# Three-branch gated attention with merge, output projection and layer normalization

A Trainium2 kernel in Tile, and a series of changes to it. Each change is traced through the code, then its result is given.

The kernel projects the input into queries, keys, values and gates, spills them to DRAM, and runs attention branches "a", "c" and "b" as units with a front, a mid and a back part. TensorE writes scores, transposes and products into eight PSUM banks split among tags `s`, `tr` and `pv`, while VectorE, ScalarE and GpSimd do the softmax, and VectorE and ScalarE the evacuations. Branch projections are queued in `fill` as steps and traced between units or output blocks; each multiplies split operands with `mm3`, gates the product and merges it into a running sum, kept in DRAM between branches. At the end `block_out` projects eight blocks of 128 tokens, adds the scaled input and normalizes, and `leave` stores. SBUF tiles come from tags such as `g` (`NG` = 23) and `h` (`NH` = 30), and order comes from tracked dependencies and from the order of first writes within a tag.

## The kernel

This version passes the check below. Parts that the changes do not touch are left out, as marked.

~~~python
from contextlib import ExitStack
import numpy as np
import concourse.bass as bass
import concourse.tile as tile
from concourse import mybir
from concourse._compat import with_exitstack
F32 = mybir.dt.float32
F32R = mybir.dt.float32r
AF = mybir.ActivationFunctionType
OP = mybir.AluOpType
PSUM = bass.MemoryType.PSUM
P = 128
S = 1024
D = 1024
KT = 8
NB = 8
BIG = 1.0e30
INIT = 3.0e38
ALPHA = 2.0 ** 0.25
EPS = 1e-5
SEL_W, CMP_W = 1024, 120
TILES = {}
# ... lines 23 to 41 left out
NT = _n
def _columns():
# ... lines 44 to 49 left out
    for key, n in TILES.items():
# ... lines 51 to 56 left out
        elif key[0] == "mg":
            cols[n] = at["mg"] + 1024 * key[1] + 128 * key[2] + i
        else:
            cols[n] = at[key[0]] + np.where(i < 64, 64 * key[1] + i, 64 * (key[1] + 4) + i - 64)
    return cols, at["bgate"] + np.arange(24)
def _constants():
    f = np.float32
    p = np.arange(P)[:, None]
    u = np.arange(SEL_W)[None, :]
    d = p + 896 - u
    sel = np.where(d >= 0, d, BIG).astype(f)
    v = np.arange(P)[None, :]
    far = np.where(v > p, p + 512 - v, BIG).astype(f)
    u = np.arange(CMP_W)[None, :]
    d = p - 16 * (u - 56) - 31
    cmp_ = np.where(d >= 0, d, BIG).astype(f)
    i, r = p % 32, p // 32
    v = np.arange(256)[None, :]
    d = i + 224 - v
    g1 = np.where((d >= 0) & (d <= 128), 4 * d, BIG).astype(f)
    g2 = np.where((d >= 0) & (d <= 512) & (d % 4 == 0), 4 * d, BIG).astype(f)
    d = 4 * i + r + 128 - v
    g0 = np.where((d >= 0) & (d <= 128), d, BIG).astype(f)
    d = p + 128 - v
    c = np.where((d >= 0) & (d <= 127), d, BIG).astype(f)
    ident = np.eye(P, dtype=f)
    rows = (p >= 31).astype(f)
    summ = ((np.arange(P)[:, None] % 32) == np.arange(24)[None, :]).astype(f)
    return np.concatenate([ident, rows, summ, sel, far, cmp_, g1, g2, g0, c], axis=1)
C_ID, C_ROW, C_SUM, C_SEL = 0, 128, 129, 153
C_A = C_SEL + SEL_W + P + CMP_W
C_C = C_A + 768
C_ALL = C_C + 256
B_STRIP = SEL_W + P + CMP_W
NG, NH, NE, NPS = 23, 30, 6, 4
LAG_MID, LAG_BACK = 3.0, 1.5
NWOP = 18
AHEAD = 2
NPR = 3
C_FIRST, B_FIRST = (0, 0), (5, 3)
A_FILL = {(0, 0): 1, (0, 2): 2, (0, 3): 3, (0, 4): 3, (0, 5): 1, (0, 6): 1, (0, 7): 1, (3, 5): 1}
T_FILL = ((0, 1), (0, 1), (1, 1), (1, 1))
TAP = None
def tap(name, ap):
    if TAP is not None:
        TAP(name, ap)
@with_exitstack
def trunk(ctx: ExitStack, tc: tile.TileContext, xt, x, w, wg, bt, bg, w1, w2, pos, sinks, wbr, wout,
          lng, lnb, const, out):
    nc = tc.nc
    a_slope = [float(2.0 ** (-8.0 * (i + 1) / 24)) for i in range(24)]
    b_slope = [float(2.0 ** -(i + 1)) for i in range(8)]
    cpool = ctx.enter_context(tc.tile_pool(name="cpool", bufs=1))
    dpsum = tc.tile_pool(name="psum", bufs=8, space=PSUM)
    psum = dpsum.__enter__()
    dram = ctx.enter_context(tc.tile_pool(name="dram", bufs=1, space=bass.MemoryType.DRAM))
    ident = cpool.tile([P, P], F32, name="ident")
    btile = cpool.tile([P, NT], F32, name="btile")
    sink = cpool.tile([P, 8], F32, name="sink")
    nsink = cpool.tile([P, 8], F32, name="nsink")
    gts = cpool.tile([P, 8, 24], F32, name="gts")
    rowm = cpool.tile([P, 1], F32, name="rowm")
    ydram = {}
    hdram = {}
    def load(dst, src):
        nc.sync.dma_start(out=dst, in_=src)
    def store(dst, src):
        nc.sync.dma_start(out=dst, in_=src)
    free = {"act": 0.0, "dve": 0.0, "pool": 0.0, "now": 0.0}
    def busy(e, us):
        free[e] = max(free[e], free["now"]) + us
    def pick(**us):
        e = min(us, key=lambda k: max(free[k], free["now"]) + us[k])
        busy(e, us[e])
        return e
    def width(ap):
        return int(np.prod(ap.shape[1:])) / 1000.0
    def evac_copy(o, i):
        n = width(i)
        if pick(act=0.05 + 0.84 * n, dve=0.07 + 1.04 * n) == "act":
            nc.scalar.copy(o, i)
        else:
            nc.vector.tensor_copy(o, i)
    def high(o, i):
        n = width(i)
        if pick(act=0.1 + 0.84 * n, dve=0.07 + 0.53 * n) == "act":
            nc.scalar.copy(o, i)
        else:
            nc.vector.tensor_copy(o, i)
    def combine(op, o, a, b):
        n = width(a)
        e = nc.gpsimd if pick(dve=0.07 + 1.04 * n, pool=0.1 + 2.2 * n) == "pool" else nc.vector
        e.tensor_tensor(o, a, b, op=op)
    def split(o_hi, o_lo, i):
        high(o_hi, i)
        combine(OP.subtract, o_lo, i, o_hi.bitcast(F32))
    def mm3(ps, hi, lo, mh, ml, first, last):
        n = len(mh)
        for k in range(n):
            h, l = hi[:, k * P:(k + 1) * P], lo[:, k * P:(k + 1) * P]
            nc.tensor.matmul(ps, h, mh[k], start=(first and k == 0), stop=False, skip_group_check=True)
            nc.tensor.matmul(ps, h, ml[k], start=False, stop=False, skip_group_check=True)
            nc.tensor.matmul(ps, l, mh[k], start=False, stop=(last and k == n - 1), skip_group_check=True)
    XOPS = ("b21", "t4", "b22", "t3", "t1", "t2", "b11")
    dpool = tc.tile_pool(name="dpool", bufs=2)
    dp = dpool.__enter__()
    xh, xl = {}, {}
    for o in XOPS:
        xh[o] = [dp.tile([P, 512], F32R, name=f"xh_{o}{j}", bufs=1) for j in range(4)]
        xl[o] = [dp.tile([P, 512], F32R, name=f"xl_{o}{j}", bufs=1) for j in range(4)]
    wgt = dp.tile([P, KT, 32], F32, tag="raw", name="wgt", bufs=2)
    load(wgt, wg)
    gsum = [psum.tile([P, 512], F32, tag="ps", name=f"gs{h}") for h in range(2)]
    for j in range(4):
        r1 = dp.tile([P, S], F32, tag="out", name=f"xr1{j}", bufs=5)
        r2 = dp.tile([P, S], F32, tag="out", name=f"xr2{j}", bufs=5)
# ... lines 173 to 181 left out
        for o in ("t1", "t2", "t3", "t4"):
            v[o] = dp.tile([P, 512], F32, tag="st", name=f"x{o}{j}", bufs=4)
        def xsplit(o, j=j, v=v):
            nc.scalar.copy(xh[o][j], v[o])
            nc.vector.tensor_sub(xl[o][j], v[o], xh[o][j].bitcast(F32))
# ... lines 187 to 198 left out
    def small_setup():
        load(ident, const[:, C_ID:C_ID + P])
        load(rowm, const[:, C_ROW:C_ROW + 1])
        load(sink, sinks.to_broadcast([P, 8]))
        nc.vector.tensor_scalar(nsink, sink, -1.0, None, op0=OP.mult)
    def gates_b():
        selm = dp.tile([P, 24], F32, tag="sel", name="selm", bufs=1)
        load(selm, const[:, C_SUM:C_SUM + 24])
        bgb = dp.tile([P, 24], F32, tag="sel2", name="bgb", bufs=1)
        load(bgb, bg.to_broadcast([P, 24]))
        gx = dp.tile([P, S], F32, tag="out", name="gx", bufs=5)
        for h in range(2):
            nc.scalar.copy(gx[:, h * 512:(h + 1) * 512], gsum[h])
        gp = psum.tile([P, 8, 24], F32, tag="ps", name="gp")
# ... lines 213 to 219 left out
    def stack(key, o):
        hi = [dp.tile([P, S], F32R, tag="out", name="hi", bufs=5) for s in range(2)]
        half_ = [(slice(0, 64), slice(64, 128)), (slice(64, 128), slice(0, 64))]
        if key[0] == "aq":
            def view(t):
                return t.rearrange("p (b i r) -> p b r i", b=8, r=4)
# ... lines 226 to 236 left out
        lo = [o.bitcast(F32R), dp.tile([P, S], F32R, tag="out", name="lo", bufs=5)]
# ... lines 238 to 245 left out
    def dense_pair(k1, k2, queue):
        n1, n2 = TILES[k1], TILES[k2]
        raw = dp.tile([P, 2, 1024], F32, tag="raw", name=f"w{n1}", bufs=2)
# ... lines 249 to 257 left out
        for o in ("s1", "s2", "s3", "s4"):
            v[o] = dp.tile([P, 512], F32, tag="st", name=f"{o}_{n1}", bufs=4)
        hi, lo = {}, {}
        def split(o):
            hi[o] = dp.tile([P, 512], F32R, tag="wop", name=f"h{o}_{n1}", bufs=NWOP)
            lo[o] = dp.tile([P, 512], F32R, tag="wop", name=f"l{o}_{n1}", bufs=NWOP)
            nc.scalar.copy(hi[o], v[o])
            nc.gpsimd.tensor_sub(lo[o], v[o], hi[o].bitcast(F32))
# ... lines 266 to 272 left out
        ps = [psum.tile([P, 512], F32, tag="ps", name=f"dn{n1}_{i}") for i in range(5)]
        tm = {o: dp.tile([P, 512], F32, tag="tm", name=f"{o}{n1}", bufs=6) for o in ("c1", "c2", "c5", "c3")}
        def prod(i, a, b, first, last):
            mm3(ps[i], hi[a], lo[a], xh[b], xl[b], first, last)
        o1 = dp.tile([P, S], F32, tag="out", name=f"o{n1}", bufs=5)
        o2 = dp.tile([P, S], F32, tag="out", name=f"o{n2}", bufs=5)
        def half(o, h, key, src):
            r = fold(key)
            if r > 1:
                return (o.rearrange("p (r c) -> p c r", r=r)[:, h * 512 // r:(h + 1) * 512 // r],
                        src.rearrange("p (c r) -> p c r", r=r))
            return o[:, h * 512:(h + 1) * 512], src
# ... lines 285 to 303 left out
        for k, o in ((k1, o1), (k2, o2)):
            if k[0] in ("bq", "cq") or k in ("bsk", "bwk", "ck") or k[0] in ("aq", "ak") and k[2] == 0:
                parts = stack(k, o)
                hdram[k] = [dram.tile([P, S], F32, name=f"h{TILES[k]}_{i}") for i in range(len(parts))]
# ... lines 308 to 310 left out
            if k[0] == "av" or k in ("bsv", "bwv", "cv"):
                v_ = dp.tile([P, 8, P], F32, tag="out", name="vt", bufs=5)
# ... lines 313 to 316 left out
            elif k[0] in ("ag", "bg", "cg"):
                t_ = dp.tile([P, S], F32, tag="out", name="gt", bufs=5)
# ... lines 319 to 321 left out
            hdram[k] = dram.tile([P, S], F32, name=f"h{TILES[k]}")
            queue.dma_start(out=hdram[k], in_=o)
    def fold(key):
        if key in ("bck", "bcv"):
            return 2
        return 4 if key[0] in ("aq", "ak", "av") and key[2] > 0 else 1
    def to_tokens(vt, v):
        for h in range(2):
            tp = psum.tile([P, 4, P], F32, tag="ps", name="tv")
            for j in range(4):
                nc.tensor.transpose(tp[:, j], vt[:, (4 * h + j) * P:(4 * h + j + 1) * P], ident)
            evac_copy(v[:, 4 * h:4 * h + 4], tp)
    kc = [cpool.tile([P, 64], F32R, name=f"kc{i}") for i in range(4)]
    vc = cpool.tile([63, 2, 64], F32, name="vc")
    btq = cpool.tile([P, NT], F32, name="btq")
# ... lines 337 to 352 left out
    dpsum.__exit__(None, None, None)
    dpool.__exit__(None, None, None)
    pools = {}
    def pool(name, **kw):
        pools[name] = tc.tile_pool(name=name, reuse_waits="tile", **kw)
        return pools[name].__enter__()
    def close(name):
        pools.pop(name).__exit__(None, None, None)
    psum = pool("apsum", bufs=2, space=PSUM)
    ap = pool("ab", bufs=2)
    def slot(name, dt=F32, shape=(P, 1024)):
        return ap.tile(list(shape), dt, tag="g", name=name, bufs=NG)
    def hslot(name, dt=F32, shape=(P, 512)):
        return ap.tile(list(shape), dt, tag="h", name=name, bufs=NH)
    def etile(n, name, i):
        return ap.tile([P, n], F32, tag=f"e{i}", name=name, bufs=NE)
    def small(n, tag):
        return ap.tile([P, n], F32, tag=tag, name=tag, bufs=8)
    def ps_s(shape, name):
        return psum.tile(shape, F32, tag="s", name=name, bufs=NPS)
    def ps_t(shape, name):
        return psum.tile(shape, F32, tag="tr", name=name, bufs=NPR)
    def ps_v(name):
        return psum.tile([P, 4, P], F32, tag="pv", name=name, bufs=8 - NPS - NPR)
    waiting = {"mid": [], "back": []}
    def drain(stage, left):
        q = waiting[stage]
        while q and sum(u[0] for u in q[1:]) >= left:
            u = q.pop(0)
            u[1 if stage == "mid" else 2]()
            if stage == "mid":
                waiting["back"].append(u)
                drain("back", LAG_BACK)
    def unit(us, front, mid, back):
        free["now"] += us
        front()
        waiting["mid"].append([us, mid, back])
        drain("mid", LAG_MID)
    def flush(n=0):
        while waiting["mid"] or waiting["back"]:
            q = waiting["mid" if waiting["mid"] else "back"]
            u = q.pop(0)
            if q is waiting["mid"]:
                u[1]()
                waiting["back"].append(u)
            else:
                u[2]()
            filled(n)
    def softmin(e, ps, strip, init, m, scale=1.0):
        busy("dve", 0.08 + 1.04 * width(e))
        nc.vector.tensor_tensor_reduce(e, ps, strip, scale, init, OP.add, OP.min, m)
    def expo(e, m, den):
        busy("act", 0.28 + 0.84 * width(e))
        nc.scalar.activation(e, e, AF.Exp, bias=m, scale=-1.0, accum_out=den)
    def scale_by(e, c):
        n = width(e)
        to = pick(dve=0.13 + 0.53 * n, pool=0.15 + 2.2 * n, act=0.19 + 0.84 * n)
        if to == "pool":
            nc.gpsimd.tensor_mul(e, e, c.to_broadcast(list(e.shape)))
        elif to == "dve":
            nc.vector.tensor_scalar(e, e, c, None, op0=OP.mult)
        else:
            nc.scalar.activation(e, e, AF.Copy, scale=c)
    def gated(key, pv, gate, cols, view=lambda t: t):
        n = cols.stop - cols.start
        h, c = divmod(cols.start, 512)
        y = hslot("y", shape=(P, n))
        busy("dve", 0.07 + 1.04 * n / 1000)
        nc.vector.tensor_mul(view(y), pv, view(gate))
        if (key, h) not in ydram:
            ydram[key, h] = dram.tile([P, 512], F32, name="y_%s%d_%d" % (*key, h))
        nc.gpsimd.dma_start(out=ydram[key, h][:, c:c + n], in_=y)
    def fetch(key, t):
        load(t if len(t.shape) == 2 else t.rearrange("p a b -> p (a b)"), hdram[key])
        return t
    def branch_steps(br, out_tile, halves=(0, 1), ahead=AHEAD, wide=False):
        bi = "abc".index(br)
        yh, yl, wt = {}, {}, {}
        def prepare(h, d):
            if d == 0:
                for p in range(4):
                    yr = hslot(f"yr{br}{p}")
                    load(yr, ydram[(br, p), h])
                    if wide:
                        both = slot(f"y{br}{p}", F32R, shape=(P, 2, 512))
                        yh[h, p], yl[h, p] = both[:, 0], both[:, 1]
                    else:
                        yh[h, p], yl[h, p] = hslot(f"yh{br}{p}", F32R), hslot(f"yl{br}{p}", F32R)
                    split(yh[h, p], yl[h, p], yr)
            raw = hslot(f"wr{br}{d}")
            hi = hslot(f"wh{br}{d}", F32R)
            lo = hslot(f"wl{br}{d}", F32R)
            load(raw, wbr[bi, d])
            split(hi, lo, raw)
            th = hslot(f"th{br}{d}")
            load(th, hdram["mg", bi, d][:, h * 512:(h + 1) * 512])
            wt[h, d] = hi, lo, th
        def step(h, d):
            hi, lo, th = wt[h, d]
            ps = psum.tile([P, 512], F32, tag="s", name="dbr", bufs=NPS)
            mm3(ps, hi, lo, [yh[h, p] for p in range(4)], [yl[h, p] for p in range(4)], True, True)
            m = hslot(f"m{br}{d}")
            busy("dve", 0.6)
            nc.vector.scalar_tensor_tensor(m, th, 1.0, ps, op0=OP.add, op1=OP.mult)
            out_tile(h, d, m)
        todo = [(h, d) for h in halves for d in range(8)]
        steps = [(0, lambda: [prepare(*hd) for hd in todo[:ahead]])]
        for i, hd in enumerate(todo):
            steps.append((2.6, lambda i=i, hd=hd: ([prepare(*x) for x in todo[i + ahead:i + ahead + 1]], step(*hd))))
        return steps
    mdram = {}
    def merge_first(h, d, m):
        mdram[h, d] = dram.tile([P, 512], F32, name=f"m1_{h}{d}")
        store(mdram[h, d], m)
    def merge_add(h, d, m):
        t = hslot(f"ma{d}")
        load(t, mdram[h, d])
        combine(OP.add, m, m, t)
    def merge_next(h, d, m):
        merge_add(h, d, m)
        mdram[h, d] = dram.tile([P, 512], F32, name=f"m2_{h}{d}")
        store(mdram[h, d], m)
    fill = []
    def filled(n=1):
        for _ in range(n):
            if fill:
                us, step = fill.pop(0)
                step()
                free["now"] += us
                for q in waiting.values():
                    if q:
                        q[-1][0] += us
    def compress_steps(which):
        w1s, d = {}, {}
        def tmp(name):
            return hslot(f"{name}{which}")
        def loads():
            h = hdram["bck" if which == 0 else "bcv"]
            d["k2"] = [tmp(f"k2{s}") for s in range(2)]
            for s in range(2):
                for o in range(2):
                    load(d["k2"][s][64 * o:64 * o + 64], h[64 * s:64 * s + 64, 512 * o:512 * o + 512])
            d["pt"] = ap.tile([P, 16], F32, tag="pos", name=f"pos{which}", bufs=2)
            load(d["pt"], pos[which])
            for c in range(4):
                chunk(c)
        def chunk(c):
            w1s[c] = hslot(f"w1_{which}{c}", shape=(P, 2, 256))
            load(w1s[c], w1[which, c])
        def first(c):
            if c == 0:
                d["ph"] = ps_s([P, 256], f"ph{which}")
            if c + 4 < 8:
                chunk(c + 4)
            st = hslot("cst", shape=(P, 2, 128))
            for s in range(2):
                src = d["k2"][s][:, 2 * c:2 * c + 8 * 62 + 2]
                for j in range(2):
                    nc.vector.tensor_scalar(st[:, j, 63 * s:63 * s + 63], src[:, j:j + 8 * 62 + 1:8],
                                            d["pt"][:, 2 * c + j:2 * c + j + 1], None, op0=OP.add)
            for j in range(2):
                nc.tensor.matmul(d["ph"][:126], st[:, j, :126], w1s[c][:, j], start=(c == 0 and j == 0),
                                 stop=(c == 7 and j == 1))
        def gelu():
            x1, x2, th = [tmp(n)[:126, :256] for n in ("cx", "cx2", "cth")]
            nc.scalar.copy(x1, d["ph"][:126])
            nc.vector.tensor_mul(x2, x1, x1)
            nc.vector.tensor_scalar(x2, x2, 0.044715, 1.0, op0=OP.mult, op1=OP.add)
            nc.vector.tensor_mul(x2, x2, x1)
            nc.scalar.activation(th, x2, AF.Tanh, scale=float(np.sqrt(2.0 / np.pi)))
            nc.vector.scalar_tensor_tensor(x1, th, 1.0, x1, op0=OP.add, op1=OP.mult)
            d["x1"] = x1
            d["wt"] = tmp("cw2")[:, :128].rearrange("p (a b) -> p a b", a=2)
            load(d["wt"], w2[which])
        def turn():
            tp = ps_t([P, 2, 126], "xtp")
            for c in range(2):
                nc.tensor.transpose(tp[:, c], d["x1"][:, c * P:(c + 1) * P], ident[:126, :126])
            d["hT"] = tmp("chT")[:, :252].rearrange("p (a b) -> p a b", a=2)
            nc.vector.tensor_copy(d["hT"], tp)
        def second_k():
            hT, wt = d["hT"], d["wt"]
            po = ps_t([P, 64], "pkc")
            for s in range(2):
                for c in range(2):
                    nc.tensor.matmul(po[64 * s:64 * s + 64, :63], wt[:, c], hT[:, c, 63 * s:63 * s + 63],
                                     start=(c == 0), stop=(c == 1), skip_group_check=True)
            t = tmp("kct")[:, :64]
            nc.vector.memset(t, 0.0)
            nc.vector.tensor_scalar(t[:, :63], po[:, :63], 0.5, None, op0=OP.mult)
            for s in range(2):
                a, b = slice(64 * s, 64 * s + 64), slice(64 - 64 * s, 128 - 64 * s)
                for c in (a, b):
                    nc.vector.tensor_copy(kc[s][c], t[a])
                    nc.vector.tensor_sub(kc[2 + s][c], t[a], kc[s][a].bitcast(F32))
        def second_v():
            hT, wt = d["hT"], d["wt"]
            po = ps_t([63, 2, 64], "pvc")
            for s in range(2):
                for c in range(2):
                    nc.tensor.matmul(po[:, s], hT[:, c, 63 * s:63 * s + 63], wt[:, c],
                                     start=(c == 0 and s == 0), stop=(c == 1), skip_group_check=True)
            nc.vector.tensor_scalar(vc, po, 0.5, None, op0=OP.mult)
        return [(0, loads)] + [(1.0, lambda c=c: first(c)) for c in range(8)] + [
            (0, gelu), (0.3, turn), (0.3, second_v if which else second_k)]
    def a_load(p):
        t = {g: [fetch((x, p, g), slot(f"{x}{p}{g}")) for x in ("aq", "ak")] for g in (1, 2)}
        t[0] = [a_near(p, 0)]
        for g in range(3):
            t[g].append(fetch(("av", p, g), slot(f"av{p}{g}", shape=(P, 8, P))))
        return t
    def a_near(p, h):
        ts = [hslot(f"a0_{p}{h}{i}") for i in range(6)]
        for t, src in zip(ts, hdram["aq", p, 0] + hdram["ak", p, 0]):
            load(t, src[:, h * 512:(h + 1) * 512])
        return [t.bitcast(F32R) for t in ts]
    def a_attention(p, t):
        strips = []
        for s in range(2):
            st = slot(f"ast{p}{s}", shape=(P, 768))
            h = 2 * p + s
            for i, g in enumerate((1, 2, 0)):
                nc.vector.tensor_scalar(st[:, 256 * i:256 * i + 256],
                                        con_a[:, 256 * i:256 * i + 256],
                                        a_slope[8 * g + h], None, op0=OP.mult)
            strips.append(st)
        u_, st = fetch(("ag", p), slot(f"ag{p}")), {}
        for b in range(NB):
            if b == 2:
                t[0].insert(1, a_near(p, 1))
            unit(1.6 + 0.1 * b, *a_unit(p, b, t, strips, u_, st))
            filled(A_FILL.get((p, b), 0))
    def a_unit(p, b, t, strips, gate, st):
# ... lines 586 to 632 left out
        def mid():
            if bl == 0:
                st["pt"] = [[slot(f"apt{p}{gb}{s}{i}", shape=(P, 4, nch, P)) for i in range(2)] for s in range(2)]
            u["z"] = z = hslot("apt0", shape=(P, 2, 2, P))
            for s in range(2):
                e = u["e"][s]
                tp = ps_t([P, 4, P], "atp")
                tq = ps_t([P, 2, P], "atq") if nch == 2 else tp[:, 2:4]
                for j in range(n1):
                    nc.tensor.transpose(tp[:, j], e[:, j * P:(j + 1) * P], ident)
# ... lines 643 to 648 left out
        def back():
            if bl == 0:
                st["pv"] = ps_v(f"apv{p}{gb}")
            pvn = st["pv"].rearrange("p r (b i) -> p r b i", b=4)
            for j in range(n0 // P):
                kb = b + 1 - n0 // P + j
                for s in range(2):
                    nc.tensor.matmul(pvn[64 * s:64 * s + 64, :, bl], v0[:, kb, 64 * s:64 * s + 64],
                                     u["z"][:, s, j].rearrange("p (r i) -> p r i", r=4),
                                     start=(bl == 0 and j == 0), stop=False, skip_group_check=True)
            if bl < 3:
                return
            for r in range(4):
                for i, v in enumerate((v1, v2)):
                    for c in range(nch):
                        for s in range(2):
                            nc.tensor.matmul(
                                pvn[64 * s:64 * s + 64, r], v[:, r, c, 64 * s:64 * s + 64],
                                u["pt"][s][i][:, :, c, 32 * r:32 * r + 32], start=False,
                                stop=(r == 3 and i == 1 and c == nch - 1), skip_group_check=True)
            cols = slice(512 * gb, 512 * gb + 512)
            gated(("a", p), pvn.rearrange("p r b i -> p b r i"), gate[:, cols], cols,
                  lambda t: t.rearrange("p (b i r) -> p b r i", b=4, r=4))
        return front, mid, back
    def stacked(key, s, h):
        t = hslot(f"{key[0]}{key[1]}{s}{h}")
        load(t, hdram[key][s][:, h * 512:(h + 1) * 512])
        return t.bitcast(F32R)
    def keys(key, first=None):
        n = 64 if first else 0
        ts = [slot(f"{key}{i}", shape=(P, 1024 + n)) for i in range(4)]
        for i, t in enumerate(ts):
            load(t[:, n:n + 1024], hdram[key][i])
            if first:
                nc.vector.tensor_copy(t[:, :n].bitcast(F32R), first[i])
        return [t.bitcast(F32R) for t in ts]
    def values(key):
        return fetch(key, slot(key, shape=(P, 8, P)))
    def scores(pss, qs, ks, b, c0, n):
        bl = slice(b % 4 * P, b % 4 * P + P)
        for s in range(2):
            for i in range(2):
                nc.tensor.matmul(pss[s], qs[s][:, bl], ks[2 * i + s][:, c0:c0 + n], start=(i == 0), stop=(i == 1))
    def halves(br, us, unit_of, first):
        for h in range(2):
            if (br, h) == ("b", 1):
                fill.extend(first_b)
            for pp in range(2):
                ps = (2 * pp, 2 * pp + 1)
                qs, gates = {}, {}
                for p in ps:
                    qs[p] = [stacked((br + "q", p), 0, h)]
                    gates[p] = hslot(f"{br}g{p}{h}")
                    qs[p].append(stacked((br + "q", p), 1, h))
                for p in ps:
                    load(gates[p], hdram[br + "g", p][:, h * 512:(h + 1) * 512])
                state = {}
                for b in range(4 * h, 4 * h + 4):
                    for p in ps:
                        n, i = 16, 8 * pp + 2 * (b % 4) + p % 2
                        if br == "c":
                            n, i = 32, 16 * h + i
                        if i >= first[h]:
                            filled(-(-len(fill) // (n - i)))
                        unit(us(b), *unit_of(p, b, qs[p], gates, state))
    def turned(state, b, s, c, w):
        g = c // w
        if (b, s, g) not in state:
            state[b, s, g] = (slot if w == 4 else hslot)("pt", shape=(P, w, 2, P))
        return state[b, s, g]
    def products(state, b, p, vs, w, br, gates):
        if p % 2 == 0:
            return
        if b % 2 == 0:
            state["pv"] = ps_v("pv").rearrange("p (q b) n -> p q b n", q=2)
        pv = state["pv"]
        for j, (v, n) in enumerate(vs):
            for s in range(2):
                nc.tensor.matmul(pv[64 * s:64 * s + 64, :, b % 2], v[s], state[b, s, j // w][:n, j % w],
                                 start=(j == 0), stop=(j == len(vs) - 1), skip_group_check=True)
        if b % 2 == 1:
            c = b % 4 // 2 * 256
            for i in range(2):
                q = p - 1 + i
                gated((br, q), pv[:, i].rearrange("p b n -> p (b n)"), gates[q][:, c:c + 256],
                      slice((b - 1) * P, (b + 1) * P))
    def b_unit(p, b, qs, gates, state):
        nsel = (b + 1) * P
        near = min(b + 1, 4) * P
        far = P if b >= 4 else 0
        tot = near + far + 64
        so, co = 896 - 128 * b, P + 56 - 8 * b
# ... lines 741 to 743 left out
        def front():
            mn = [small(3, "mn") for s in range(2)]
            for s in range(2):
                u["e1"].append(etile(nsel, "be1", 0))
                u["e2"].append(etile(tot, "be2", 1))
            sl = [b_slope[p + 4 * s] for s in range(2)]
            for c, c1 in zip(cut, cut[1:]):
                ps = [ps_s([P, 512], "bs1") for s in range(2)]
                scores([x[:, :c1 - c] for x in ps], qs, kse, b, c, c1 - c)
                for s in range(2):
# ... lines 754 to 758 left out
                    softmin(u["e1"][s][:, i - 64:c1 - 64], ps[s][:, i - c:c1 - c], con_b[:, so + i - 64:so + c1 - 64],
                            mn[s][:, 1:2] if c else INIT, mn[s][:, 1:2], sl[s])
            ps = [ps_s([P, 512], "bs2") for s in range(2)]
            scores([x[:, :near] for x in ps], qs, kwi, b, (b + 1) * P - near, near)
# ... lines 763 to 781 left out
        def mid():
            nfar = (near + far) // P
            for s in range(2):
                e1, e2 = u["e1"][s], u["e2"][s]
                units = [(e1, j, P) for j in range(b + 1)] + [(e2, j, P) for j in range(nfar)] + [(e2, nfar, 64)]
                for u0 in range(0, len(units), 4):
                    us = units[u0:u0 + 4]
                    tp = ps_t([P, 4, P], "btp")
                    for j, (e, k, n) in enumerate(us):
                        nc.tensor.transpose(tp[:n, j], e[:, k * P:k * P + n], ident)
                    pt = turned(state, b, s, u0, 4)[:, :, p % 2]
                    nf = sum(n == P for _, _, n in us)
                    if nf:
                        evac_copy(pt[:, :nf], tp[:, :nf])
                    if nf < len(us):
                        evac_copy(pt[:64, nf], tp[:64, nf])
        def back():
            vs = [vse[:, j] for j in range(b + 1)]
            vs += [vwi[:, b + 1 - near // P + j] for j in range(near // P)]
            vs += [vwi[:, b - 4]] if far else []
            vs = [([v[:, :64], v[:, 64:]], P) for v in vs] + [([vc[:, 0], vc[:, 1]], 63)]
            products(state, b, p, vs, 4, "b", gates)
        return front, mid, back
    def c_unit(p, b, qs, gates, state):
        n = 256 if b else 128
        nk = n // P
        u = {}
        def front():
# ... lines 810 to 813 left out
            for s in range(2):
                h = p + 4 * s
                nc.gpsimd.tensor_copy(u["e"][s][:, n:n + 1], nsink[:, h:h + 1])
                softmin(u["e"][s][:, :n], ps[s][:, :n], con_c[:, 256 - n:256], nsink[:, h:h + 1], mn[:, s:s + 1],
                        b_slope[h])
# ... lines 819 to 822 left out
        def mid():
            tp = ps_t([P, 2, 2, P], "ctp")
            for s in range(2):
                for j in range(nk):
                    nc.tensor.transpose(tp[:, s, j], u["e"][s][:, j * P:(j + 1) * P], ident)
            for s in range(2):
                evac_copy(turned(state, b, s, 0, 2)[:, :nk, p % 2], tp[:, s, :nk])
        def back():
            vs = [vcc[:, b + 1 - nk + j] for j in range(nk)]
            products(state, b, p, [([v[:, :64], v[:, 64:]], P) for v in vs], 2, "c", gates)
        return front, mid, back
    wo, ms = [], {}
    def out_weights():
        for k in range(KT):
            w, hi, lo = slot(f"wo{k}"), slot(f"woh{k}", F32R), slot(f"wol{k}", F32R)
            load(w, wout[k])
            split(hi, lo, w)
            wo.append((hi, lo))
    def merged(h, d, m):
        ms[h, d] = hslot(f"mh{h}{d}", F32R), hslot(f"ml{h}{d}", F32R)
        split(*ms[h, d], m)
    def merge_last(h, d, m):
        merge_add(h, d, m)
        merged(h, d, m)
    late = []
    def block_out(b, n=(0, 0)):
        h, cm = b // 4, slice(b % 4 * P, b % 4 * P + P)
        c = slice(b * P, (b + 1) * P)
        halves_ = [slice(i * 512, (i + 1) * 512) for i in range(2)]
        xr, sq = etile(1024, f"xres{b}", 0), etile(1024, f"sq{b}", 0)
        load(xr, x[c, :])
        nc.scalar.mul(xr, xr, ALPHA)
        mu, v_ = small(5, "mu"), small(4, "vv")
        for i, ch in enumerate(halves_):
            ps = ps_s([P, 512], "do")
            for k in range(KT):
                (mh, ml), (hi, lo) = ms[h, k], wo[k]
                nc.tensor.matmul(ps, mh[:, cm], hi[:, ch], start=(k == 0), stop=False)
                nc.tensor.matmul(ps, mh[:, cm], lo[:, ch], start=False, stop=False)
                nc.tensor.matmul(ps, ml[:, cm], hi[:, ch], start=False, stop=(k == KT - 1))
            nc.vector.scalar_tensor_tensor(xr[:, ch], ps, 0.25, xr[:, ch], op0=OP.mult, op1=OP.add,
                                           accum_out=mu[:, i:i + 1])
            filled(n[i])
        nc.vector.tensor_add(mu[:, 2:3], mu[:, 0:1], mu[:, 1:2])
        nc.vector.tensor_scalar(mu[:, 3:4], mu[:, 2:3], -1.0 / D, None, op0=OP.mult)
        nc.scalar.activation(sq, xr, AF.Square, bias=mu[:, 3:4], scale=1.0, accum_out=mu[:, 4:5])
        nc.vector.scalar_tensor_tensor(xr, xr, mu[:, 3:4], gb, op0=OP.add, op1=OP.mult)
        nc.vector.tensor_scalar(v_[:, 0:1], mu[:, 4:5], 1.0 / D, EPS, op0=OP.mult, op1=OP.add)
        nc.scalar.activation(v_[:, 1:2], v_[:, 0:1], AF.Sqrt)
        nc.vector.reciprocal(v_[:, 2:3], v_[:, 1:2])
        nc.vector.scalar_tensor_tensor(v_[:, 3:4], v_[:, 0:1], v_[:, 2:3], v_[:, 1:2], op0=OP.mult, op1=OP.add)
        nc.vector.reciprocal(v_[:, 0:1], v_[:, 3:4])
        nc.vector.tensor_scalar(v_[:, 1:2], v_[:, 0:1], 2.0, None, op0=OP.mult)
        for ch in halves_ if b == NB - 1 else [slice(0, D)]:
            nc.vector.scalar_tensor_tensor(sq[:, ch], xr[:, ch], v_[:, 1:2], bb[:, ch], op0=OP.mult, op1=OP.add)
            late.append((out[c, ch], sq[:, ch]))
    def leave(n=0):
        while len(late) > n:
            store(*late.pop(0))
    con_a = slot("con_a", shape=(P, 768))
    load(con_a, const[:, C_A:C_A + 768])
    t = a_load(0)
    fill += compress_steps(0) + compress_steps(1)
    a_attention(0, t)
    con_c = ap.tile([P, 256], F32, name="con_c", bufs=1)
    load(con_c, const[:, C_C:C_C + 256])
    con_f = ap.tile([P, P + CMP_W], F32, name="con_f", bufs=1)
    load(con_f, const[:, C_SEL + SEL_W:C_SEL + B_STRIP])
    for p in range(1, 4):
        a_attention(p, a_load(p))
    kc_, vcc = keys("ck"), values("cv")
    fill += branch_steps("a", merge_first)
    halves("c", lambda b: 0.9, c_unit, C_FIRST)
    con_b = slot("con_b")
    load(con_b, const[:, C_SEL:C_SEL + SEL_W])
    kse, kwi = keys("bsk", kc), keys("bwk")
    vse, vwi = values("bsv"), values("bwv")
    fill += branch_steps("c", merge_next)
    first_b, last_b = branch_steps("b", merge_next, (0,)), branch_steps("b", merge_last, (1,), 2, True)
    halves("b", lambda b: 0.7 + 0.35 * 2 * (min(b + 1, 5) + b + 1), b_unit, B_FIRST)
    flush()
    filled(99)
    out_weights()
    gb, bb = slot("lng"), slot("lnb")
    load(gb, lng.to_broadcast([P, D]))
    load(bb, lnb.to_broadcast([P, D]))
    for d in range(8):
        m = hslot(f"m{d}")
        load(m, mdram[0, d])
        merged(0, d, m)
    fill += last_b
    for b in range(4):
        block_out(b, T_FILL[b])
    filled(99)
    leave(1)
    for b in range(4, 8):
        block_out(b)
        leave(0 if b == 7 else 1)
    close("ab")
    close("apsum")
def build(arrays):
    import concourse.bacc as bacc
    nc = bacc.Bacc("TRN2", target_bir_lowering=False, num_devices=1)
    args = [nc.dram_tensor(f"in_{n}", a.shape, mybir.dt.from_np(a.dtype), kind="ExternalInput").ap()
            for n, a in arrays.items()]
    out = nc.dram_tensor("out_0", (S, D), F32, kind="ExternalOutput").ap()
    with tile.TileContext(nc, schedule_with_timeline_sim=True) as tc:
        trunk(tc, *args, out)
    return nc
def layout(inputs):
    g = {k: np.asarray(v) for k, v in inputs.items()}
    x = np.ascontiguousarray(g["x"][0])
    cols, gate = _columns()
# ... lines 936 to 957 left out
def kernel(**inputs):
    from concourse.bass_utils import run_bass_kernel_spmd
    arrays = layout(inputs)
    nc = build(arrays)
    r = run_bass_kernel_spmd(nc, [{f"in_{n}": a for n, a in arrays.items()}], core_ids=[0])
    return np.asarray(r.results[0]["out_0"]).reshape(1, S, D)
~~~

## The check

Each version is built for the chip and then run in the instruction-level simulator with its race detector on. The run must end, and the outputs must be finite and agree with the reference within bounds. A version can fail by a data race (a PSUM bank conflict among them), a semaphore race, a deadlock, NaN or inf, wrong values, a read of memory that it has not written, or a refusal by the build. The simulator fills memory that was never written with NaN and refuses most reads of bytes that still belong to an earlier tile. Tile gives a tile its slot at its first write; tiles of one tag take their slots in the order in which the code first writes them, while other ready work may be reordered; a deadlock over slots is found when the kernel is built.

## Change 1, to the kernel above

~~~diff
--- before.py
+++ after.py
@@ -95,7 +95,7 @@
 NPR = 3
 C_FIRST, B_FIRST = (0, 0), (5, 3)
 A_FILL = {(0, 0): 1, (0, 2): 2, (0, 3): 3, (0, 4): 3, (0, 5): 1, (0, 6): 1, (0, 7): 1, (3, 5): 1}
-T_FILL = ((0, 1), (0, 1), (1, 1), (1, 1))
+T_FILL = ((0, 1), (1, 1), (1, 2), (2, 2))
 TAP = None
 def tap(name, ap):
     if TAP is not None:
@@ -425,7 +425,7 @@
     def fetch(key, t):
         load(t if len(t.shape) == 2 else t.rearrange("p a b -> p (a b)"), hdram[key])
         return t
-    def branch_steps(br, out_tile, halves=(0, 1), ahead=AHEAD, wide=False):
+    def branch_steps(br, out_tile, halves=(0, 1), ahead=AHEAD):
         bi = "abc".index(br)
         yh, yl, wt = {}, {}, {}
         def prepare(h, d):
@@ -433,11 +433,8 @@
                 for p in range(4):
                     yr = hslot(f"yr{br}{p}")
                     load(yr, ydram[(br, p), h])
-                    if wide:
-                        both = slot(f"y{br}{p}", F32R, shape=(P, 2, 512))
-                        yh[h, p], yl[h, p] = both[:, 0], both[:, 1]
-                    else:
-                        yh[h, p], yl[h, p] = hslot(f"yh{br}{p}", F32R), hslot(f"yl{br}{p}", F32R)
+                    yh[h, p] = hslot(f"yh{br}{p}", F32R)
+                    yl[h, p] = hslot(f"yl{br}{p}", F32R)
                     split(yh[h, p], yl[h, p], yr)
             raw = hslot(f"wr{br}{d}")
             hi = hslot(f"wh{br}{d}", F32R)
@@ -898,7 +895,7 @@
     kse, kwi = keys("bsk", kc), keys("bwk")
     vse, vwi = values("bsv"), values("bwv")
     fill += branch_steps("c", merge_next)
-    first_b, last_b = branch_steps("b", merge_next, (0,)), branch_steps("b", merge_last, (1,), 2, True)
+    first_b, last_b = branch_steps("b", merge_next, (0,)), branch_steps("b", merge_last, (1,), 2)
     halves("b", lambda b: 0.7 + 0.35 * 2 * (min(b + 1, 5) + b + 1), b_unit, B_FIRST)
     flush()
     filled(99)
~~~

The change drops the `wide` option, so the last branch's `yh` and `yl` take eight slots of tag `h` instead of four of tag `g`, and raises `T_FILL` so more steps of `last_b` run among the first four blocks. Two things are to be checked: whether `mm3` still receives matching `[P, 512]` operands, and whether `NH` slots suffice until `block_out(3)` has read `ms[0, k]`.

`hslot` has the default shape `(P, 512)`, so each `yh[h, p]` and `yl[h, p]` is a [128, 512] F32R tile, like `both[:, 0]` before. `mm3` receives matching operands.

`ms[0, k]` holds 16 of the 30 slots until the second-half matmuls of `block_out(3)`, and `yh` and `yl` hold 8 until d = 7. Six remain. The third entry of `last_b`, traced in block 1, prepares d = 3. Even with the products of d = 0, 1 and 2 run early, the six become `th` of d = 1 and 2, the pair `ms[1, 0]`, and `raw` and `hi` of d = 3. Now `lo` of d = 3 finds no slot. `raw` and `hi` are kept for it, each `th` waits for an `m` first written after it, and `ms[1, 0]` waits for block 4.

Only block 3 can free slots. The new `T_FILL` traces steps d = 3 and 4 before it, so their `ps` precede its own in tag `s`. The `ps` of d = 4 needs `hi` of d = 4, which follows `lo` of d = 3 in tag `h`. The circle is closed.

Verdict: it deadlocks.

Result: the version deadlocked.

~~~text
DeadlockException: Deadlock detected!
Tile wlb3_15665 (needed by I-15668, InstTensorTensor from kernel.py::149) is waiting for a slot of tag 'h' of pool 'ab' (bufs=30); all of that tag's slots are held by mh00_15420, mh01_15426, mh02_15432, mh03_15438, mh04_15444, mh05_15450, mh06_15456, mh07_15462, mh10_15633, ml00_15421, ml01_15427, ml02_15433, ml03_15439, ml04_15445, ml05_15451, ml06_15457, ml07_15463, ml10_15634, thb1_15562, thb2_15613, whb3_15664, wrb3_15663, yhb0_15526, yhb1_15532, yhb2_15538, yhb3_15544, ylb0_15527, ylb1_15533, ylb2_15539, ylb3_15545.
If the tiles on a line above must be live at the same time, raise bufs= for their tag or give some of them another tag.
  line 958, in kernel: nc = build(arrays)
  line 926, in build: with tile.TileContext(nc, schedule_with_timeline_sim=True) as tc:
~~~

## Change 2, to the kernel above

~~~diff
--- before.py
+++ after.py
@@ -91,11 +91,11 @@
 NG, NH, NE, NPS = 23, 30, 6, 4
 LAG_MID, LAG_BACK = 3.0, 1.5
 NWOP = 18
-AHEAD = 2
+AHEAD, AHEAD_LAST = 2, 2
 NPR = 3
 C_FIRST, B_FIRST = (0, 0), (5, 3)
 A_FILL = {(0, 0): 1, (0, 2): 2, (0, 3): 3, (0, 4): 3, (0, 5): 1, (0, 6): 1, (0, 7): 1, (3, 5): 1}
-T_FILL = ((0, 1), (0, 1), (1, 1), (1, 1))
+T_FILL = ((0, 1), (1, 1), (1, 1), (1, 2))
 TAP = None
 def tap(name, ap):
     if TAP is not None:
@@ -446,9 +446,13 @@
             split(hi, lo, raw)
             th = hslot(f"th{br}{d}")
             load(th, hdram["mg", bi, d][:, h * 512:(h + 1) * 512])
-            wt[h, d] = hi, lo, th
+            before = None
+            if br != "a":
+                before = hslot(f"ma{br}{d}")
+                load(before, mdram[h, d])
+            wt[h, d] = hi, lo, th, before
         def step(h, d):
-            hi, lo, th = wt[h, d]
+            hi, lo, th, before = wt.pop((h, d))
             ps = psum.tile([P, 512], F32, tag="s", name="dbr", bufs=NPS)
             mm3(ps, hi, lo, [yh[h, p] for p in range(4)], [yl[h, p] for p in range(4)], True, True)
             m = hslot(f"m{br}{d}")
@@ -461,16 +465,8 @@
             steps.append((2.6, lambda i=i, hd=hd: ([prepare(*x) for x in todo[i + ahead:i + ahead + 1]], step(*hd))))
         return steps
     mdram = {}
-    def merge_first(h, d, m):
-        mdram[h, d] = dram.tile([P, 512], F32, name=f"m1_{h}{d}")
-        store(mdram[h, d], m)
-    def merge_add(h, d, m):
-        t = hslot(f"ma{d}")
-        load(t, mdram[h, d])
-        combine(OP.add, m, m, t)
-    def merge_next(h, d, m):
-        merge_add(h, d, m)
-        mdram[h, d] = dram.tile([P, 512], F32, name=f"m2_{h}{d}")
+    def spill(h, d, m):
+        mdram[h, d] = dram.tile([P, 512], F32, name=f"m_{h}{d}")
         store(mdram[h, d], m)
     fill = []
     def filled(n=1):
@@ -841,9 +837,6 @@
     def merged(h, d, m):
         ms[h, d] = hslot(f"mh{h}{d}", F32R), hslot(f"ml{h}{d}", F32R)
         split(*ms[h, d], m)
-    def merge_last(h, d, m):
-        merge_add(h, d, m)
-        merged(h, d, m)
     late = []
     def block_out(b, n=(0, 0)):
         h, cm = b // 4, slice(b % 4 * P, b % 4 * P + P)
@@ -891,14 +884,14 @@
     for p in range(1, 4):
         a_attention(p, a_load(p))
     kc_, vcc = keys("ck"), values("cv")
-    fill += branch_steps("a", merge_first)
+    fill += branch_steps("a", spill)
     halves("c", lambda b: 0.9, c_unit, C_FIRST)
     con_b = slot("con_b")
     load(con_b, const[:, C_SEL:C_SEL + SEL_W])
     kse, kwi = keys("bsk", kc), keys("bwk")
     vse, vwi = values("bsv"), values("bwv")
-    fill += branch_steps("c", merge_next)
-    first_b, last_b = branch_steps("b", merge_next, (0,)), branch_steps("b", merge_last, (1,), 2, True)
+    fill += branch_steps("c", spill)
+    first_b, last_b = branch_steps("b", spill, (0,)), branch_steps("b", merged, (1,), AHEAD_LAST, True)
     halves("b", lambda b: 0.7 + 0.35 * 2 * (min(b + 1, 5) + b + 1), b_unit, B_FIRST)
     flush()
     filled(99)
~~~

The change loads the earlier sum in `prepare` as `before`, replaces the `merge_*` functions with `spill` and `merged`, and raises `T_FILL`. Two things are to be checked: whether the `m` handed to `spill` and `merged` contains the earlier branches' contribution, and whether the `NH` slots of tag `h` cover the `before` tiles and the earlier steps of `last_b`.

`step` takes `hi, lo, th, before = wt.pop((h, d))` and writes `m` with one `scalar_tensor_tensor` over `th` and `ps`, that is `(th + 1) * ps`. The next line is `out_tile(h, d, m)`. `before` enters neither. `spill` then rebinds `mdram[h, d]` to a fresh tile holding `m` alone, so branch "c" replaces the product of "a" and branch "b" replaces that of "c". `merged` splits an `m` of branch "b" alone into `ms[1, d]`, and `mdram[0, d]` likewise feeds `ms[0, d]`.

For the slots, six entries of `last_b` come before the second half of block 3. Its `ps` follows that of d = 4 in tag `s`, and the fourth entry prepares d = 4. There `ms[0, k]` holds 16, `ms[1, 0]` and `ms[1, 1]` hold 4, d = 2 and 3 hold 6, and `raw`, `hi`, `lo`, `th` add 4: exactly 30. `raw` leaves before `before` is written, and `before` leaves after its load. The slots suffice.

The run ends, but `block_out` projects one branch of three, so the output is wrong.

Verdict: it gives wrong values.

Result: the version gave wrong values.

~~~text
output 0 (1, 1024, 1024): relative error 3.769e-02 (under 2e-2 is asked for); farthest at (0, 0, 133): 2.1395764350891113 for -0.5600301623344421
~~~

## Change 3, to the kernel above

~~~diff
--- before.py
+++ after.py
@@ -91,11 +91,12 @@
 NG, NH, NE, NPS = 23, 30, 6, 4
 LAG_MID, LAG_BACK = 3.0, 1.5
 NWOP = 18
-AHEAD = 2
+AHEAD, AHEAD_LAST = 2, 2
 NPR = 3
 C_FIRST, B_FIRST = (0, 0), (5, 3)
 A_FILL = {(0, 0): 1, (0, 2): 2, (0, 3): 3, (0, 4): 3, (0, 5): 1, (0, 6): 1, (0, 7): 1, (3, 5): 1}
-T_FILL = ((0, 1), (0, 1), (1, 1), (1, 1))
+T_FILL = ((0, 1), (1, 1), (1, 1), (1, 2))
+ORDER = {"c": ((0, 1, 2, 3), (4, 5, 6, 7)), "b": ((0, 1, 2, 3), (6, 7, 4, 5))}
 TAP = None
 def tap(name, ap):
     if TAP is not None:
@@ -446,14 +447,20 @@
             split(hi, lo, raw)
             th = hslot(f"th{br}{d}")
             load(th, hdram["mg", bi, d][:, h * 512:(h + 1) * 512])
-            wt[h, d] = hi, lo, th
+            before = None
+            if br != "a":
+                before = hslot(f"ma{br}{d}")
+                load(before, mdram[h, d])
+            wt[h, d] = hi, lo, th, before
         def step(h, d):
-            hi, lo, th = wt[h, d]
+            hi, lo, th, before = wt.pop((h, d))
             ps = psum.tile([P, 512], F32, tag="s", name="dbr", bufs=NPS)
             mm3(ps, hi, lo, [yh[h, p] for p in range(4)], [yl[h, p] for p in range(4)], True, True)
             m = hslot(f"m{br}{d}")
             busy("dve", 0.6)
             nc.vector.scalar_tensor_tensor(m, th, 1.0, ps, op0=OP.add, op1=OP.mult)
+            if before is not None:
+                combine(OP.add, m, m, before)
             out_tile(h, d, m)
         todo = [(h, d) for h in halves for d in range(8)]
         steps = [(0, lambda: [prepare(*hd) for hd in todo[:ahead]])]
@@ -461,16 +468,8 @@
             steps.append((2.6, lambda i=i, hd=hd: ([prepare(*x) for x in todo[i + ahead:i + ahead + 1]], step(*hd))))
         return steps
     mdram = {}
-    def merge_first(h, d, m):
-        mdram[h, d] = dram.tile([P, 512], F32, name=f"m1_{h}{d}")
-        store(mdram[h, d], m)
-    def merge_add(h, d, m):
-        t = hslot(f"ma{d}")
-        load(t, mdram[h, d])
-        combine(OP.add, m, m, t)
-    def merge_next(h, d, m):
-        merge_add(h, d, m)
-        mdram[h, d] = dram.tile([P, 512], F32, name=f"m2_{h}{d}")
+    def spill(h, d, m):
+        mdram[h, d] = dram.tile([P, 512], F32, name=f"m_{h}{d}")
         store(mdram[h, d], m)
     fill = []
     def filled(n=1):
@@ -703,9 +702,9 @@
                 for p in ps:
                     load(gates[p], hdram[br + "g", p][:, h * 512:(h + 1) * 512])
                 state = {}
-                for b in range(4 * h, 4 * h + 4):
+                for j, b in enumerate(ORDER[br][h]):
                     for p in ps:
-                        n, i = 16, 8 * pp + 2 * (b % 4) + p % 2
+                        n, i = 16, 8 * pp + 2 * j + p % 2
                         if br == "c":
                             n, i = 32, 16 * h + i
                         if i >= first[h]:
@@ -841,9 +840,6 @@
     def merged(h, d, m):
         ms[h, d] = hslot(f"mh{h}{d}", F32R), hslot(f"ml{h}{d}", F32R)
         split(*ms[h, d], m)
-    def merge_last(h, d, m):
-        merge_add(h, d, m)
-        merged(h, d, m)
     late = []
     def block_out(b, n=(0, 0)):
         h, cm = b // 4, slice(b % 4 * P, b % 4 * P + P)
@@ -862,11 +858,9 @@
                 nc.tensor.matmul(ps, ml[:, cm], hi[:, ch], start=False, stop=(k == KT - 1))
             nc.vector.scalar_tensor_tensor(xr[:, ch], ps, 0.25, xr[:, ch], op0=OP.mult, op1=OP.add,
                                            accum_out=mu[:, i:i + 1])
-            filled(n[i])
         nc.vector.tensor_add(mu[:, 2:3], mu[:, 0:1], mu[:, 1:2])
         nc.vector.tensor_scalar(mu[:, 3:4], mu[:, 2:3], -1.0 / D, None, op0=OP.mult)
         nc.scalar.activation(sq, xr, AF.Square, bias=mu[:, 3:4], scale=1.0, accum_out=mu[:, 4:5])
-        nc.vector.scalar_tensor_tensor(xr, xr, mu[:, 3:4], gb, op0=OP.add, op1=OP.mult)
         nc.vector.tensor_scalar(v_[:, 0:1], mu[:, 4:5], 1.0 / D, EPS, op0=OP.mult, op1=OP.add)
         nc.scalar.activation(v_[:, 1:2], v_[:, 0:1], AF.Sqrt)
         nc.vector.reciprocal(v_[:, 2:3], v_[:, 1:2])
@@ -891,14 +885,14 @@
     for p in range(1, 4):
         a_attention(p, a_load(p))
     kc_, vcc = keys("ck"), values("cv")
-    fill += branch_steps("a", merge_first)
+    fill += branch_steps("a", spill)
     halves("c", lambda b: 0.9, c_unit, C_FIRST)
     con_b = slot("con_b")
     load(con_b, const[:, C_SEL:C_SEL + SEL_W])
     kse, kwi = keys("bsk", kc), keys("bwk")
     vse, vwi = values("bsv"), values("bwv")
-    fill += branch_steps("c", merge_next)
-    first_b, last_b = branch_steps("b", merge_next, (0,)), branch_steps("b", merge_last, (1,), 2, True)
+    fill += branch_steps("c", spill)
+    first_b, last_b = branch_steps("b", spill, (0,)), branch_steps("b", merged, (1,), AHEAD_LAST, True)
     halves("b", lambda b: 0.7 + 0.35 * 2 * (min(b + 1, 5) + b + 1), b_unit, B_FIRST)
     flush()
     filled(99)
~~~

The change prefetches the earlier sum as `before` and adds it in `step`, reorders the "b" blocks through `ORDER`, and removes two lines from `block_out`. Two things are to be checked: whether `products` still meets each even block directly before its odd partner, and whether `block_out` still applies the mean `mu[:, 3:4]` and the gain `gb` before writing `sq`.

`ORDER["b"][1]` is `(6, 7, 4, 5)`. For odd `p`, `products` opens `state["pv"]` at blocks 6 and 4 and passes it to `gated` at 7 and 5, and `unit` drains its queues first in, first out. The gate column `b % 4 // 2 * 256` is 256 for block 7 and 0 for block 5, and `slice((b - 1) * P, (b + 1) * P)` follows `b` too. Each pair stays adjacent and lands in its own columns.

In `block_out`, `mu[:, 3:4]` is the negated mean. `Square` uses it as bias, so `mu[:, 4:5]` and the scale in `v_[:, 1:2]` are right. The line that put `(xr + mu[:, 3:4]) * gb` into `xr` is deleted. The final instruction still computes `xr * v_[:, 1:2] + bb`, now on the raw `xr`. Neither the mean nor the gain reaches `sq`.

The deleted `filled(n[i])` only moves `last_b` into `filled(99)`, ahead of `block_out(4)`, so `ms[1, k]` is still written. Every row leaves without centring and without `gb`: wrong values.

Verdict: it gives wrong values.

Result: the version gave wrong values.

~~~text
output 0 (1, 1024, 1024): relative error 8.766e-01 (under 2e-2 is asked for); farthest at (0, 661, 72): 4.950563430786133 for 38.958274841308594
~~~

## Change 4, to the kernel above

~~~diff
--- before.py
+++ after.py
@@ -425,7 +425,7 @@
     def fetch(key, t):
         load(t if len(t.shape) == 2 else t.rearrange("p a b -> p (a b)"), hdram[key])
         return t
-    def branch_steps(br, out_tile, halves=(0, 1), ahead=AHEAD, wide=False):
+    def branch_steps(br, out_tile, halves=(0, 1), ahead=AHEAD):
         bi = "abc".index(br)
         yh, yl, wt = {}, {}, {}
         def prepare(h, d):
@@ -433,11 +433,8 @@
                 for p in range(4):
                     yr = hslot(f"yr{br}{p}")
                     load(yr, ydram[(br, p), h])
-                    if wide:
-                        both = slot(f"y{br}{p}", F32R, shape=(P, 2, 512))
-                        yh[h, p], yl[h, p] = both[:, 0], both[:, 1]
-                    else:
-                        yh[h, p], yl[h, p] = hslot(f"yh{br}{p}", F32R), hslot(f"yl{br}{p}", F32R)
+                    yh[h, p] = hslot(f"yh{br}{p}", F32R)
+                    yl[h, p] = hslot(f"yl{br}{p}", F32R)
                     split(yh[h, p], yl[h, p], yr)
             raw = hslot(f"wr{br}{d}")
             hi = hslot(f"wh{br}{d}", F32R)
@@ -898,7 +895,7 @@
     kse, kwi = keys("bsk", kc), keys("bwk")
     vse, vwi = values("bsv"), values("bwv")
     fill += branch_steps("c", merge_next)
-    first_b, last_b = branch_steps("b", merge_next, (0,)), branch_steps("b", merge_last, (1,), 2, True)
+    first_b, last_b = branch_steps("b", merge_next, (0,)), branch_steps("b", merge_last, (1,), 2)
     halves("b", lambda b: 0.7 + 0.35 * 2 * (min(b + 1, 5) + b + 1), b_unit, B_FIRST)
     flush()
     filled(99)
~~~

The change removes the `wide` option, so the `yh` and `yl` of `last_b` become eight separate tiles of tag `h` instead of halves of four tiles of tag `g`. Two things are to be checked: whether the `NH` slots let the steps run between blocks proceed while `ms[0, k]` is still held, and whether `yh` and `yl` stay intact until the last `mm3` that reads them.

`T_FILL` is unchanged, so five entries of `last_b` precede the second half of block 3. `ms[0, k]` holds 16 of 30 slots and `yh`, `yl` hold 8. With ready products run early, the other six become `th` of d = 1 and 2, the pair `ms[1, 0]`, and `raw` and `hi` of d = 3; `lo` of d = 3 waits for `ms[0, k]`.

In tag `s`, block 3's second `ps` follows those of d = 1, 2 and 3. The first two are written, and the third's first matmul reads only `hi` of d = 3 and `yh`, both written. They hold three of `NPS` = 4 slots; the `ps` of blocks between leave through `xr`. `block_out(3)` takes the fourth slot, reads `ms[0, k]` for the last time, and 16 slots return. Preparing d = 7 then needs 8 + 10 + 6 + 4 = 28.

`prepare` writes `yh` and `yl` once, at d = 0 of half 1. A tile's release depends on all its accessors, and the last is `mm3` of d = 7. No later `h` tile can take those slots earlier, so both stay intact.

Verdict: it passes the check.

Result: the version passed the check.

## Change 5, on top of change 4

~~~diff
--- before.py
+++ after.py
@@ -95,7 +95,8 @@
 NPR = 3
 C_FIRST, B_FIRST = (0, 0), (5, 3)
 A_FILL = {(0, 0): 1, (0, 2): 2, (0, 3): 3, (0, 4): 3, (0, 5): 1, (0, 6): 1, (0, 7): 1, (3, 5): 1}
-T_FILL = ((0, 1), (0, 1), (1, 1), (1, 1))
+T_FILL = ((0, 1), (1, 1), (1, 1), (1, 2))
+ORDER = {"c": ((0, 1, 2, 3), (4, 5, 6, 7)), "b": ((0, 1, 2, 3), (6, 7, 4, 5))}
 TAP = None
 def tap(name, ap):
     if TAP is not None:
@@ -425,7 +426,7 @@
     def fetch(key, t):
         load(t if len(t.shape) == 2 else t.rearrange("p a b -> p (a b)"), hdram[key])
         return t
-    def branch_steps(br, out_tile, halves=(0, 1), ahead=AHEAD):
+    def branch_steps(br, out_tile, halves=(0, 1), ahead=AHEAD, wide=False):
         bi = "abc".index(br)
         yh, yl, wt = {}, {}, {}
         def prepare(h, d):
@@ -841,16 +842,15 @@
     def merge_last(h, d, m):
         merge_add(h, d, m)
         merged(h, d, m)
-    late = []
-    def block_out(b, n=(0, 0)):
+    def block_out(b):
         h, cm = b // 4, slice(b % 4 * P, b % 4 * P + P)
         c = slice(b * P, (b + 1) * P)
-        halves_ = [slice(i * 512, (i + 1) * 512) for i in range(2)]
         xr, sq = etile(1024, f"xres{b}", 0), etile(1024, f"sq{b}", 0)
         load(xr, x[c, :])
         nc.scalar.mul(xr, xr, ALPHA)
         mu, v_ = small(5, "mu"), small(4, "vv")
-        for i, ch in enumerate(halves_):
+        for i in range(2):
+            ch = slice(i * 512, (i + 1) * 512)
             ps = ps_s([P, 512], "do")
             for k in range(KT):
                 (mh, ml), (hi, lo) = ms[h, k], wo[k]
@@ -859,23 +859,19 @@
                 nc.tensor.matmul(ps, ml[:, cm], hi[:, ch], start=False, stop=(k == KT - 1))
             nc.vector.scalar_tensor_tensor(xr[:, ch], ps, 0.25, xr[:, ch], op0=OP.mult, op1=OP.add,
                                            accum_out=mu[:, i:i + 1])
-            filled(n[i])
         nc.vector.tensor_add(mu[:, 2:3], mu[:, 0:1], mu[:, 1:2])
         nc.vector.tensor_scalar(mu[:, 3:4], mu[:, 2:3], -1.0 / D, None, op0=OP.mult)
         nc.scalar.activation(sq, xr, AF.Square, bias=mu[:, 3:4], scale=1.0, accum_out=mu[:, 4:5])
-        nc.vector.scalar_tensor_tensor(xr, xr, mu[:, 3:4], gb, op0=OP.add, op1=OP.mult)
         nc.vector.tensor_scalar(v_[:, 0:1], mu[:, 4:5], 1.0 / D, EPS, op0=OP.mult, op1=OP.add)
         nc.scalar.activation(v_[:, 1:2], v_[:, 0:1], AF.Sqrt)
         nc.vector.reciprocal(v_[:, 2:3], v_[:, 1:2])
         nc.vector.scalar_tensor_tensor(v_[:, 3:4], v_[:, 0:1], v_[:, 2:3], v_[:, 1:2], op0=OP.mult, op1=OP.add)
         nc.vector.reciprocal(v_[:, 0:1], v_[:, 3:4])
         nc.vector.tensor_scalar(v_[:, 1:2], v_[:, 0:1], 2.0, None, op0=OP.mult)
-        for ch in halves_ if b == NB - 1 else [slice(0, D)]:
-            nc.vector.scalar_tensor_tensor(sq[:, ch], xr[:, ch], v_[:, 1:2], bb[:, ch], op0=OP.mult, op1=OP.add)
-            late.append((out[c, ch], sq[:, ch]))
-    def leave(n=0):
-        while len(late) > n:
-            store(*late.pop(0))
+        nc.vector.tensor_scalar(xr, xr, mu[:, 3:4], v_[:, 1:2], op0=OP.add, op1=OP.mult)
+        nc.vector.tensor_mul(sq, xr, gb)
+        nc.gpsimd.tensor_add(sq, sq, bb)
+        nc.sync.dma_start(out=out[c, :], in_=sq)
     con_a = slot("con_a", shape=(P, 768))
     load(con_a, const[:, C_A:C_A + 768])
     t = a_load(0)
@@ -907,14 +903,12 @@
         m = hslot(f"m{d}")
         load(m, mdram[0, d])
         merged(0, d, m)
+    for b in range(4):
+        block_out(b)
     fill += last_b
-    for b in range(4):
-        block_out(b, T_FILL[b])
     filled(99)
-    leave(1)
     for b in range(4, 8):
         block_out(b)
-        leave(0 if b == 7 else 1)
     close("ab")
     close("apsum")
 def build(arrays):
~~~

The change runs the first four blocks before `last_b`, stores each block directly, and splits the final normalization into three instructions, one on GpSimd. Two things are to be checked: whether the new sequence over `xr`, `gb` and `bb` equals the old normalization, and whether every `ms[1, k]` can get its `h` slots and be written before `block_out(4)` reads it.

The version it starts from computes `(xr + mu[:, 3:4]) * gb`, then multiplies by `v_[:, 1:2]` and adds `bb`. The new lines compute `(xr + mu[:, 3:4]) * v_[:, 1:2]`, multiply by `gb` into `sq`, and add `bb`. These are the same factors in another order. `Square` also writes `sq`, but only its `accum_out` is used, and the tracked write order puts `tensor_mul` after it. `sq` and `bb` lie in SBUF, so the GpSimd add respects the rule of the Trainium skill's PSUM page that GpSimd has no PSUM access. The store of `out[c, :]` reads the finished `sq`, once per block, for all eight blocks.

Blocks 0 to 3 now precede every tile of `last_b`, in tags `h` and `s` alike, so their matmuls return the 16 slots of `ms[0, k]` unaided. Then `yh` and `yl` take 8. Preparing d = 7 is the fullest point: 8, plus 10 for `ms[1, 0]` to `ms[1, 4]`, plus 6 for d = 5 and 6, plus 4, gives 28 of 30. `filled(99)` traces all nine entries before `block_out(4)`, so every `ms[1, k]` is written before its matmuls read it.

Verdict: it passes the check.

Result: the version passed the check.

## Change 6, to the kernel above

~~~diff
--- before.py
+++ after.py
@@ -91,7 +91,7 @@
 NG, NH, NE, NPS = 23, 30, 6, 4
 LAG_MID, LAG_BACK = 3.0, 1.5
 NWOP = 18
-AHEAD = 2
+AHEAD, AHEAD_LAST = 2, 2
 NPR = 3
 C_FIRST, B_FIRST = (0, 0), (5, 3)
 A_FILL = {(0, 0): 1, (0, 2): 2, (0, 3): 3, (0, 4): 3, (0, 5): 1, (0, 6): 1, (0, 7): 1, (3, 5): 1}
@@ -446,14 +446,20 @@
             split(hi, lo, raw)
             th = hslot(f"th{br}{d}")
             load(th, hdram["mg", bi, d][:, h * 512:(h + 1) * 512])
-            wt[h, d] = hi, lo, th
+            before = None
+            if br != "a":
+                before = hslot(f"ma{br}{d}")
+                load(before, mdram[h, d])
+            wt[h, d] = hi, lo, th, before
         def step(h, d):
-            hi, lo, th = wt[h, d]
+            hi, lo, th, before = wt.pop((h, d))
             ps = psum.tile([P, 512], F32, tag="s", name="dbr", bufs=NPS)
             mm3(ps, hi, lo, [yh[h, p] for p in range(4)], [yl[h, p] for p in range(4)], True, True)
             m = hslot(f"m{br}{d}")
             busy("dve", 0.6)
             nc.vector.scalar_tensor_tensor(m, th, 1.0, ps, op0=OP.add, op1=OP.mult)
+            if before is not None:
+                combine(OP.add, m, m, before)
             out_tile(h, d, m)
         todo = [(h, d) for h in halves for d in range(8)]
         steps = [(0, lambda: [prepare(*hd) for hd in todo[:ahead]])]
@@ -461,16 +467,8 @@
             steps.append((2.6, lambda i=i, hd=hd: ([prepare(*x) for x in todo[i + ahead:i + ahead + 1]], step(*hd))))
         return steps
     mdram = {}
-    def merge_first(h, d, m):
-        mdram[h, d] = dram.tile([P, 512], F32, name=f"m1_{h}{d}")
-        store(mdram[h, d], m)
-    def merge_add(h, d, m):
-        t = hslot(f"ma{d}")
-        load(t, mdram[h, d])
-        combine(OP.add, m, m, t)
-    def merge_next(h, d, m):
-        merge_add(h, d, m)
-        mdram[h, d] = dram.tile([P, 512], F32, name=f"m2_{h}{d}")
+    def spill(h, d, m):
+        mdram[h, d] = dram.tile([P, 512], F32, name=f"m_{h}{d}")
         store(mdram[h, d], m)
     fill = []
     def filled(n=1):
@@ -841,9 +839,6 @@
     def merged(h, d, m):
         ms[h, d] = hslot(f"mh{h}{d}", F32R), hslot(f"ml{h}{d}", F32R)
         split(*ms[h, d], m)
-    def merge_last(h, d, m):
-        merge_add(h, d, m)
-        merged(h, d, m)
     late = []
     def block_out(b, n=(0, 0)):
         h, cm = b // 4, slice(b % 4 * P, b % 4 * P + P)
@@ -891,14 +886,14 @@
     for p in range(1, 4):
         a_attention(p, a_load(p))
     kc_, vcc = keys("ck"), values("cv")
-    fill += branch_steps("a", merge_first)
+    fill += branch_steps("a", spill)
     halves("c", lambda b: 0.9, c_unit, C_FIRST)
     con_b = slot("con_b")
     load(con_b, const[:, C_SEL:C_SEL + SEL_W])
     kse, kwi = keys("bsk", kc), keys("bwk")
     vse, vwi = values("bsv"), values("bwv")
-    fill += branch_steps("c", merge_next)
-    first_b, last_b = branch_steps("b", merge_next, (0,)), branch_steps("b", merge_last, (1,), 2, True)
+    fill += branch_steps("c", spill)
+    first_b, last_b = branch_steps("b", spill, (0,)), branch_steps("b", merged, (1,), AHEAD_LAST, True)
     halves("b", lambda b: 0.7 + 0.35 * 2 * (min(b + 1, 5) + b + 1), b_unit, B_FIRST)
     flush()
     filled(99)
~~~

The change loads the earlier sum in `prepare` as `before`, adds it to `m` in `step`, and replaces the `merge_*` functions with `spill` and `merged`. Two things are to be checked: whether `mdram[h, d]` already names the preceding branch's sum when `prepare` loads it, and whether the `NH` slots of tag `h` suffice with each `before` held from `prepare` to `step`.

`fill` is popped from the front, and the entries of "a" are added before those of "c", `first_b` behind "c", and `last_b` after `filled(99)`. When `prepare` of a branch runs, all steps of the preceding branch for that half are traced, so `spill` has bound `mdram[h, d]`. The load of `before` follows that store through the same tile. `combine(OP.add, m, m, before)` comes ahead of `out_tile`, so the next `spill` or `merged` receives the running sum.

A prepared d now holds four slots: `hi`, `lo`, `th`, `before`. In `last_b`, `ms[0, k]` holds 16. The third entry reaches 16, plus 2 for `ms[1, 0]`, plus 12 for d = 1, 2 and 3, which is 30, with `raw` gone after its split. In tag `s`, block 3's second `ps` follows only steps up to d = 3, whose `hi` and `lo` are now written. Its matmuls therefore run and return 16 slots. At the half change of "c", the products of (0, 6) and (0, 7) have their operands prepared and release the first eight `yh` and `yl`.

Verdict: it passes the check.

Result: the version passed the check.

## Change 7, to the kernel above

~~~diff
--- before.py
+++ after.py
@@ -862,7 +862,6 @@
                 nc.tensor.matmul(ps, ml[:, cm], hi[:, ch], start=False, stop=(k == KT - 1))
             nc.vector.scalar_tensor_tensor(xr[:, ch], ps, 0.25, xr[:, ch], op0=OP.mult, op1=OP.add,
                                            accum_out=mu[:, i:i + 1])
-            filled(n[i])
         nc.vector.tensor_add(mu[:, 2:3], mu[:, 0:1], mu[:, 1:2])
         nc.vector.tensor_scalar(mu[:, 3:4], mu[:, 2:3], -1.0 / D, None, op0=OP.mult)
         nc.scalar.activation(sq, xr, AF.Square, bias=mu[:, 3:4], scale=1.0, accum_out=mu[:, 4:5])
@@ -898,7 +897,7 @@
     kse, kwi = keys("bsk", kc), keys("bwk")
     vse, vwi = values("bsv"), values("bwv")
     fill += branch_steps("c", merge_next)
-    first_b, last_b = branch_steps("b", merge_next, (0,)), branch_steps("b", merge_last, (1,), 2, True)
+    first_b, last_b = branch_steps("b", merge_next, (0,)), branch_steps("b", merge_last, (1,), 2)
     halves("b", lambda b: 0.7 + 0.35 * 2 * (min(b + 1, 5) + b + 1), b_unit, B_FIRST)
     flush()
     filled(99)
@@ -910,14 +909,12 @@
         m = hslot(f"m{d}")
         load(m, mdram[0, d])
         merged(0, d, m)
+    for b in range(4):
+        block_out(b)
     fill += last_b
-    for b in range(4):
-        block_out(b, T_FILL[b])
     filled(99)
-    leave(1)
     for b in range(4, 8):
         block_out(b)
-        leave(0 if b == 7 else 1)
     close("ab")
     close("apsum")
 def build(arrays):
~~~

The change runs all of `last_b` after the first four blocks, puts its `yh` and `yl` in tag `h`, and removes the calls of `filled` in `block_out` and of `leave`. Two things are to be checked: whether the `NH` slots suffice for `yh`, `yl` and `ms[1, d]` once the first blocks are done, and whether every pair appended to `late` is stored to `out`.

Blocks 0 to 3 are traced before `fill += last_b`, and their matmuls are the last readers of `ms[0, k]`, so its 16 slots of tag `h` return without any step of `last_b`. `yh` and `yl` then take 8. Preparing d = 7 is the fullest point: 8, plus 10 for `ms[1, 0]` to `ms[1, 4]`, plus 6 for d = 5 and 6, plus 4, which is 28 of 30. `filled(99)` runs all nine entries ahead of `block_out(4)`. The slots suffice.

`block_out` ends with `late.append((out[c, ch], sq[:, ch]))`, which records a pair in a Python list and issues no instruction. Blocks 0 to 6 append one pair each and block 7 appends two, nine in all. The DMA is issued by `store(*late.pop(0))` inside `leave`. The diff deletes both `leave(1)` and `leave(0 if b == 7 else 1)`, and after the loop come only `close("ab")` and `close("apsum")`. All nine pairs stay in the list.

Every `sq` is computed and none is copied to `out`. The output tensor is never written, and the simulator fills unwritten memory with NaN.

Verdict: it produces NaN or inf.

Result: the version produced NaN or inf.

~~~text
output 0 (1, 1024, 1024): relative error nan (under 2e-2 is asked for); farthest at (0, 0, 0): nan for 7.654928684234619; 1048576 of 1048576 elements are not finite
~~~
